# A change to a kernel

A Trainium2 kernel in raw Bass. Each change is traced through the code before it is run; then its result is given, and at the end why.

## The inputs

From the reference program:

~~~python
D_MODEL = 1024
BATCH = 1
SEQ = 512
DEPTH = 2
GRID_W = 64
CTX_LEN = 256
HEAD_DIM = 64
N_GROUPS = 4
MIX_WIDTH = D_MODEL
GROUP_WIDTH = MIX_WIDTH // N_GROUPS
GROUP_HEADS = GROUP_WIDTH // HEAD_DIM
Q_BLOCK = 128
ROPE_THETA = 10000.0
NORM_EPS = 1e-6
NEG_INF = -1e30
GQA_KV_HEADS = 2
MLA_Q_RANK = D_MODEL // 4
MLA_KV_RANK = D_MODEL // 8
MLA_NOPE_DIM = 64
MLA_ROPE_DIM = 32
MLA_V_DIM = GROUP_WIDTH // GROUP_HEADS
RWKV_DECAY_LORA = 64
RWKV_ICLR_LORA = 64
RWKV_GATE_LORA = 160
RWKV_GN_EPS = 64e-5
SWA_KV_HEADS = 2
WINDOW = 128
D_FF = 4 * D_MODEL
A_COLS = GROUP_WIDTH + 2 * GQA_KV_HEADS * HEAD_DIM
B_COLS = MLA_Q_RANK + MLA_KV_RANK + MLA_ROPE_DIM
C_COLS = 3 * GROUP_WIDTH + RWKV_DECAY_LORA + RWKV_ICLR_LORA + RWKV_GATE_LORA
D_COLS = GROUP_WIDTH + 2 * SWA_KV_HEADS * HEAD_DIM
IN_COLS = A_COLS + B_COLS + C_COLS + D_COLS
IN_CUTS = (A_COLS, A_COLS + B_COLS, A_COLS + B_COLS + C_COLS)
kernel_name = 'hybrid_parallel_group_flow_block'
~~~

The reference program's inputs, by name, type and shape:

~~~text
x: float32 [1, 512, 1024]
c: float32 [1, 1024]
ctx: float32 [1, 256, 1024]
c_ctx: float32 [1024]
w_mod: float32 [2, 1024, 6144]
b_mod: float32 [2, 6144]
g_pre_mix: float32 [2, 1024]
g_post_mix: float32 [2, 1024]
g_pre_mlp: float32 [2, 1024]
g_post_mlp: float32 [2, 1024]
w_in: float32 [2, 1024, 2496]
gqa_q_norm: float32 [2, 64]
gqa_k_norm: float32 [2, 64]
mla_q_norm: float32 [2, 256]
mla_kv_norm: float32 [2, 128]
mla_w_uq: float32 [2, 256, 384]
mla_w_ukv: float32 [2, 128, 512]
rwkv_mu: float32 [2, 1056]
rwkv_w0: float32 [2, 2, 256]
rwkv_w2: float32 [2, 2, 64, 256]
rwkv_a0: float32 [2, 2, 256]
rwkv_a2: float32 [2, 2, 64, 256]
rwkv_k_k: float32 [2, 2, 256]
rwkv_k_a: float32 [2, 2, 256]
rwkv_r_k: float32 [2, 4, 64]
rwkv_g2: float32 [2, 160, 256]
rwkv_ln_w: float32 [2, 256]
rwkv_ln_b: float32 [2, 256]
swa_sink: float32 [2, 4]
w_out: float32 [2, 1024, 1024]
w_mlp1: float32 [2, 1024, 4096]
w_mlp2: float32 [2, 4096, 1024]
~~~

## The kernel

This version passes the check below. Parts that the changes do not touch are left out, as marked.

~~~python
from contextlib import ExitStack
import concourse.bass as bass
from concourse import mybir
import numpy as np
ALU = mybir.AluOpType
ACT = mybir.ActivationFunctionType
AX = mybir.AxisListType
F32 = mybir.dt.float32
BF16 = mybir.dt.bfloat16
F32R = mybir.dt.float32r
ds = bass.ds
P = 128
DM = 1024
KT = DM // P
LAT = 512
CTX = 256
TOK = LAT + CTX
NBL, NBC = LAT // P, CTX // P
NB = NBL + NBC
DEPTH = 2
NZ = 20
NMOD = 48
SLOTS = 4
SLAB = 1024
FFG = 4
F_IN = NMOD // SLOTS
F_OUT = F_IN + NZ // SLOTS
F_MLP = F_OUT + KT // SLOTS
FILLS = F_MLP + 2 * FFG * KT // SLOTS
T_OUT = NZ // SLOTS
T_MLP = T_OUT + KT // SLOTS
TILES = T_MLP + 2 * FFG * KT // SLOTS
EPS = 1e-6
GN_EPS = 64e-5
DECAY = 0.6065306597126334
CH = 64
LEVELS = (2, 4, 8, 16, 32)
NEG = -1e30
A_Q, A_K, A_V, D_Q, D_K, D_V, C_Q, C_KV = 0, 2, 3, 4, 6, 7, 8, 10
R_R, R_K, R_V, R_WA, R_GL, R_MISC = 11, 13, 15, 17, 18, 19
PC = {}
# ... lines 42 to 47 left out
NPC = _at
K_ID, K_ONES, K_BD, K_ROT64, K_ROT96 = range(5)
NKF = 5
MASKS_DIR = 2 + 2 + len(LEVELS)
NKM = 2 * MASKS_DIR
W_QB, W_KB, W_VB, W_VA, W_VD = 0, 3072, 6144, 7680, 8448
W_ROPE, W_WMASK, W_UQ, W_UKV = 9472, 11520, 13056, 13824
W_P, W_PT, W_QT = 14336, 15872, 17408
W_U, W_KD, W_G, W_LN = 0, 0, 3072, 17920
W_SCR, SCR = 4608, 6144
W_W2A2, W_G2A, W_G2B, W_SMASK, W_SG, W_A, W_RN = 6400, 7424, 7680, 7936, 8704, 11776, 14848
W_ST = W_SCR + 2 * SCR
WORK = 18432
W_HI, W_LO, W_SPLIT = 0, KT * TOK, 14336
def backbone(nc, xT_d, cT_d, pcol_d, constf_d, constm_d, rope_d, wmask_d, wmod_d, win_d, wout_d, w1_d, w2_d,
             uq_d, ukv_d, w2a2_d, g2_d, ln_d, smask_d, out_d):
    with ExitStack() as ctx:
        place = {}
        def sb(name, cols, dt=F32):
            place[name] = nc.sbuf_base
            return ctx.enter_context(nc.sbuf_tensor(name, [P, cols], dt))
        def sem(name):
            return ctx.enter_context(nc.semaphore(name))
        xT = sb("xT", KT * TOK)
# ... lines 72 to 76 left out
        kf = sb("kf", NKF * P)
# ... lines 78 to 86 left out
        ps = ctx.enter_context(nc.psum_tensor("ps", [P, 4096], F32))
        xv = xT[:, :].rearrange("p (k t) -> p k t", k=KT)
# ... lines 89 to 92 left out
        ident, ones, bd = (kf[:, k * P:(k + 1) * P] for k in (K_ID, K_ONES, K_BD))
# ... lines 94 to 96 left out
        def wv(at, *dims):
            n = int(np.prod(dims))
            if len(dims) == 1:
                return work[:, at:at + n]
            if len(dims) == 2:
                return work[:, at:at + n].rearrange("p (a b) -> p a b", a=dims[0])
            return work[:, at:at + n].rearrange("p (a b c) -> p a b c", a=dims[0], b=dims[1])
# ... lines 104 to 114 left out
        def parts(name, over, at, cols):
            return nc.alloc_sbuf_tensor_at(name, [P, cols], F32R, offset=place[over] + 4 * at)
# ... lines 117 to 128 left out
        sq = zv[:, KT:2 * KT, :]
        NS, RS = 3400, 2560
        rs = ps[:, RS:RS + TOK]
        rcol = small[:, 80:80 + NB]
        AS, ASPREAD = 2900, (1024, 2048, 0, 3072, 1024)
        KS, BONUS = 3844, 3900
# ... lines 135 to 143 left out
        G = []
# ... lines 145 to 161 left out
        def mask(g, k, n=1):
            o = (g * MASKS_DIR + k) * P
            return km[:, o:o + n * P]
        s_const = sem("s_const")
        s_x = sem("s_x")
# ... lines 167 to 176 left out
        s_sq = sem("s_sq")
# ... lines 178 to 185 left out
        s_xup = sem("s_xup")
# ... lines 187 to 189 left out
        s_dve = sem("s_dve")
# ... lines 191 to 228 left out
        s_ksp = sem("s_ksp")
        s_kkn = sem("s_kkn")
        s_prep = sem("s_prep")
        s_bonin = sem("s_bonin")
        s_bonps = sem("s_bonps")
        s_bon = sem("s_bon")
        def pair(name):
            return [sem(f"{name}{g}") for g in range(2)]
# ... lines 237 to 250 left out
        def streams(l):
            return ((NBL, 0), (NBC, NBL)) if l < DEPTH - 1 else ((NBL, 0),)
        SQ = 3 * KT
        SCAN = ((NBC, NBL), (NBL, 0))
        def segs(l, mixed):
            if l == DEPTH - 1 and mixed:
                return ((0, 0, LAT),)
            return ((0, 0, LAT), (1, LAT, TOK))
        class Chain:
            def __init__(self, eng, s):
                self.eng, self.s, self.n, self.i, self.per, self.mark = eng, s, 0, None, 0, 0
            def link(self, ins):
                ins.then_inc(self.s, 1)
                self.n += 1
                if self.i is None:
                    self.eng.wait_ge(self.s, self.n)
                else:
                    self.eng.wait_ge(self.s, self.i * self.per + self.n)
            def enter(self, i, per):
                self.i, self.per, self.mark = i, per, self.n
            def leave(self, trips):
                assert self.n - self.mark == self.per, (self.n - self.mark, self.per)
                self.n = self.mark + trips * self.per
                self.i = None
        ROPES = [("kr", R_MISC)] + [(64, tile) for tile in (A_Q, A_Q + 1, A_K, D_Q, D_Q + 1, D_K)] + [("q", h) for h in range(4)]
        HEADS = [(h, h // 2, slice(64 * (h % 2), 64 * (h % 2) + 64)) for h in range(4)]
        def own_half(o, half):
            return ps[:, o:o + 512].rearrange("p (f c) -> p f c", f=2)[:, :, half * 192:half * 192 + 64]
        block = ctx.enter_context(nc.Block())
        @block.sync
        def _(sp):
            sp.dma_start(cT[:, :], cT_d).then_inc(s_const, 16)
            sp.dma_start(pcol[:, :].rearrange("p (l n) -> p l n", l=DEPTH),
                         pcol_d.rearrange("l p n -> p l n")).then_inc(s_const, 16)
            sp.dma_start(kf[:, :], constf_d).then_inc(s_const, 16)
            used = [0]
            def stream(src, first, n):
                with sp.Fori(0, n // SLOTS) as i:
                    for q in range(SLOTS):
                        sp.wait_ge(s_used[q], 1 + used[0] + i)
                        sp.dma_start(slab[:, q * SLAB:(q + 1) * SLAB],
                                     src[ds(first + i * SLOTS + q, 1), :, :].rearrange("a p n -> (a p) n")
                                     ).then_inc(s_slab[q], 16)
                used[0] += n // SLOTS
            for l in range(DEPTH):
                stream(wmod_d, l * NMOD, NMOD // 2)
                if l == 0:
                    for k in range(KT):
                        sp.dma_start(xv[:, k, :], xT_d[:, k, :]).then_inc(s_x, 16)
                stream(wmod_d, l * NMOD + NMOD // 2, NMOD // 2)
                if l == 0:
                    sp.dma_start(zT[:, 0:NKM * P], constm_d).then_inc(s_maskraw, 16)
                stream(win_d, l * NZ, NZ)
                stream(wout_d, l * KT, KT)
                with sp.Fori(0, FFG) as i:
                    for half, src in ((0, w1_d), (1, w2_d)):
                        for k in range(KT):
                            q = k % SLOTS
                            sp.wait_ge(s_used[q], 1 + i * 4 + (used[0] + 2 * half + k // SLOTS))
                            sp.dma_start(slab[:, q * SLAB:(q + 1) * SLAB],
                                         src[ds(i * KT + (l * FFG * KT + k), 1), :, :].rearrange("a p n -> (a p) n")
                                         ).then_inc(s_slab[q], 16)
                used[0] += 4 * FFG
            sp.wait_ge(s_xup, DEPTH * 2 * KT)
            sp.dma_start(out_d, xv[:, :, 0:LAT]).then_inc(s_out, 16)
            sp.wait_ge(s_out, 16)
        @block.gpsimd
        def _(pool):
# ... lines 319 to 322 left out
            def split(q, fill, tile, hi_done=None):
                src = slab[:, q * SLAB:(q + 1) * SLAB]
                if hi_done is None:
                    pool.wait_ge(s_slab[q], (fill + 1) * 16)
                    pool.wait_ge(s_tile[(q - 2) % SLOTS], tile + (2 if q >= 2 else 1))
                    pool.sem_inc(s_sawslab, 1)
                    ch.link(pool.tensor_copy(whi[q % 2], src))
                else:
                    pool.wait_ge(s_whi, hi_done)
                pool.tensor_tensor(wlo[q % 2], src, whi[q % 2], ALU.subtract).then_inc(s_used[q], 1)
            def splits(n, per, fill, tile, hi=None):
                with pool.Fori(0, n) as i:
                    ch.enter(i, per * SLOTS if hi is None else per * SLOTS // 2)
                    for j in range(per):
                        for q in range(SLOTS):
                            k = j * SLOTS + q - KT
                            done = None if hi is None or k < 0 else i * KT + (hi + k + 1)
                            split(q, i * per + (fill + j), i * per + (tile + j), done)
                    ch.leave(n)
            for l in range(DEPTH):
                pool.wait_ge(s_modT, l + 1)
                for dst, src in ((rope, rope_d), (wmask, wmask_d), (uq, uq_d[l]), (ukv, ukv_d[l])):
# ... lines 345 to 383 left out
                for n, b0 in SCAN:
                    with pool.Fori(0, n) as i:
# ... lines 386 to 396 left out
                        for g in range(2):
# ... lines 398 to 400 left out
                            ch.link(pool.tensor_tensor(
                                r["tt"], r["abr"][:, :, 0:P],
                                mask(g, 3).unsqueeze(1).to_broadcast([P, 4, P]), ALU.mult))
                            pool.tensor_tensor(r["tt"], r["tt"], ident.unsqueeze(1).to_broadcast([P, 4, P]),
                                               ALU.add).then_inc(s_tti[g], 1)
                        ch.leave(n)
# ... lines 407 to 409 left out
                splits(FFG, 4, FILLS * l + F_MLP, TILES * l + T_MLP, FFG * KT * l)
                t = TOK if l < DEPTH - 1 else LAT
                for k in range(1, KT):
                    pool.wait_ge(s_sq, SQ * l + 2 * KT + k + 1)
                    ins = pool.tensor_tensor(sq[:, 0, 0:t], sq[:, 0, 0:t], sq[:, k, 0:t], ALU.add)
                    if k < KT - 1:
                        ch.link(ins)
                ins.then_inc(s_acc, 1)
        @block.scalar
        def _(act):
            nc_ = nc.scalar
            def par(l, name, k=0):
                return pcol[:, l * NPC + PC[name] + k:l * NPC + PC[name] + k + 1]
            act.wait_ge(s_const, 48)
            nc_.activation(silu[:, :], cT[:, :], ACT.Sigmoid).then_inc(s_silu, 1)
            def squares(l, which, src):
                t = TOK if which == 0 or l < DEPTH - 1 else LAT
                for k in range(KT):
                    if which == 0 and l == 0:
                        act.wait_ge(s_x, 16 * KT)
                    elif which == 0:
                        act.wait_ge(s_xup, 16 * l - 8 + k + 1)
                    elif which == 2:
                        act.wait_ge(s_xup, 16 * l + k + 1)
                    else:
                        act.wait_ge(s_ev2, 1 + 32 * l + 24 + k + 1)
                    nc_.activation(sq[:, k, 0:t], src[:, k, 0:t], ACT.Square).then_inc(s_sq, 1)
            def root(n, nb):
                act.wait_ge(s_ssq, n + 1)
                nc_.activation(rcol[:, 0:nb], ps[:, NS:NS + nb], ACT.Sqrt, scale=1.0 / DM,
                               bias=eps[:, 0:1]).then_inc(s_rt, 1)
            def first_parts(l, which):
                for k in range(KT):
                    act.wait_ge(s_xn, 16 * l + 4 * which + k + 1)
                    if which == 0:
                        ins = nc_.activation(pre_hi[0][:, k, :], hv[:, k, :], ACT.Copy)
                    else:
                        for s, a, b in segs(l, True):
                            ins = nc_.activation(pre_hi[2][:, k, a:b], hv[:, k, a:b], ACT.Identity,
                                                 bias=mv[:, 24 + k, s:s + 1])
                    ins.then_inc(s_h, 1)
            for l in range(DEPTH):
                def modulation(first):
                    with act.Fori(0, 6) as i:
                        act.wait_ge(s_used[3], 1 + i + (FILLS * l + first + 1))
                        nc_.activation(work[0:2, ds(i * 512 + first * 512, 512)], ps[0:2, 3584:4096],
                                       ACT.Copy).then_inc(s_modrow, 1)
                modulation(0)
                squares(l, 0, xv)
                root(4 * l, NB)
                modulation(6)
                first_parts(l, 0)
                act.wait_ge(s_masks, 1)
                with act.Fori(0, NZ // SLOTS) as i:
                    for q in range(SLOTS):
                        act.wait_ge(s_tile[q], 1 + i + (TILES * l + 1))
                        nc_.activation(zT[:, ds(i * (SLOTS * TOK) + q * TOK, TOK)],
                                       ps[:, (q % 2) * 1024:(q % 2) * 1024 + TOK], ACT.Copy).then_inc(s_ev, 1)
                act.wait_ge(s_ev, 1 + 60 * l + NZ)
                for n, tile in enumerate((A_Q, A_Q + 1, A_K, C_Q, C_Q + 1, C_KV)):
                    nc_.activation(work[:, n * TOK:(n + 1) * TOK], zv[:, tile, :], ACT.Square).then_inc(s_psq, 1)
# ... lines 471 to 474 left out
                for n in range(12):
                    act.wait_ge(s_pair, 12 * l + n + 1)
                    o = (n % 2) * 3072
                    if n == 0:
                        ins = nc_.activation(wv(W_VA, TOK), ps[:, o:o + TOK], ACT.Copy)
                    elif n == 1:
                        nc_.activation(wv(W_VD + P, LAT), ps[:, o:o + LAT], ACT.Copy)
                        ins = nc_.activation(wv(W_VD + 6 * P, CTX), ps[:, o + LAT:o + TOK], ACT.Copy)
                    elif n < 6:
                        ins = nc_.activation(qB[0:96, n - 2, :], ps[0:96, o:o + TOK], ACT.Copy)
                    elif n < 10:
                        ins = nc_.activation(kB[0:64, n - 6, :], ps[0:64, o:o + TOK], ACT.Copy)
                    elif n == 10:
                        ins = nc_.activation(wv(W_VB, 1024), ps[:, o:o + 1024], ACT.Copy)
                    else:
# ... lines 490 to 495 left out
                for n, b0 in streams(l):
                    nk = NB if b0 == 0 else NBC
                    with act.Fori(0, n) as i:
# ... lines 499 to 507 left out
                        def exps(h):
                            act.wait_ge(s_nm, it * 12 + (h + 1))
                            masked = h >= 8 and b0 == 0
                            w = 640 if masked else nk * P
                            if h >= 2:
                                act.wait_ge(s_T, it * 12 + (h - 1))
                            src = prob[:, h % 2, 0:w] if masked else ps[:, (h % 2) * 1024:(h % 2) * 1024 + w]
                            nc_.activation(prob[:, h % 2, 0:w], src, ACT.Exp, bias=small[:, h:h + 1],
                                           accum_out=small[:, 16 + h:17 + h]).then_inc(s_P, 1)
                            if h >= 8:
                                nc_.activation(small[:, 32 + h:33 + h], par(l, "sink", h - 8), ACT.Exp,
                                               bias=small[:, h:h + 1]).then_inc(s_es, 1)
                        def turned(h):
                            act.wait_ge(s_T, it * 12 + (h + 1))
                            if h >= 2:
                                act.wait_ge(s_O, it * 12 + (h - 1))
                            w = LAT if nk == NB else P
                            nc_.activation(probT[:, h % 2, 0:w], ps[:, 2048:2048 + w], ACT.Copy).then_inc(s_pta, 1)
# ... lines 526 to 565 left out
                for n, b0 in SCAN:
# ... lines 567 to 620 left out
                    step0 = step0 + n
                nbk = NB if l < DEPTH - 1 else NBL
                act.wait_ge(s_rout, 2 * l + 1)
                nc_.activation(small[:, 48:48 + 4 * nbk], small[:, 48:48 + 4 * nbk], ACT.Sqrt).then_inc(s_rt, 1)
                for f in range(KT):
                    act.wait_ge(s_ot, KT * l + f + 1)
                    t = nbk * P
                    nc_.activation(o_hi[:, f, 0:t], ps[:, (f % 2) * 1024:(f % 2) * 1024 + t], ACT.Copy).then_inc(s_ote, 1)
                t = TOK if l < DEPTH - 1 else LAT
                with act.Fori(0, KT // SLOTS) as i:
                    for q in range(SLOTS):
# ... lines 632 to 635 left out
                root(4 * l + 1, nbk)
                squares(l, 2, xv)
                root(4 * l + 2, nbk)
                first_parts(l, 2)
                with act.Fori(0, FFG) as i:
                    def second_weights(k):
                        q = k % SLOTS
                        act.wait_ge(s_slab[q], i * 64 + 16 * (FILLS * l + F_MLP + 2 + k // SLOTS + 1))
                        act.wait_ge(s_tile[(q - 2) % SLOTS], 1 + i * 4 + (TILES * l + T_MLP + 2 + (k - 2) // SLOTS + 1))
                        nc_.activation(whi[q % 2], slab[:, q * SLAB:(q + 1) * SLAB], ACT.Copy).then_inc(s_whi, 1)
# ... lines 646 to 652 left out
                    for k in range(2, KT):
                        second_weights(k)
                squares(l, 3, yT)
                root(4 * l + 3, nbk)
        @block.vector
        def _(dve):
            ch = Chain(dve, s_dve)
            V = nc.vector
            def pars(l, name, n, k=0):
                return pcol[:, l * NPC + PC[name] + k:l * NPC + PC[name] + k + n]
# ... lines 663 to 665 left out
            def gn_roots(n):
                return n // 4 + (1 if n % 4 else 0)
            def add_square(l, which, k, t):
                if which == 1:
                    dve.wait_ge(s_ev, 1 + 60 * l + NZ + k + 1)
                else:
                    dve.wait_ge(s_sq, SQ * l + (which // 2) * KT + k + 1)
                ins = V.tensor_tensor(sq[:, 0, 0:t], sq[:, 0, 0:t], sq[:, k, 0:t], ALU.add)
                if k < KT - 1:
                    ch.link(ins)
                else:
                    ins.then_inc(s_acc, 1)
            def inverse_root(n, t):
                dve.wait_ge(s_rt, n + 1 + gn_roots(n))
                V.reciprocal(rcol[:, 0:t // P], rcol[:, 0:t // P]).then_inc(s_rec, 1)
                dve.wait_ge(s_rs, n + 1)
            def before_mixer(l):
                for k in range(KT + 1):
                    if k < KT:
                        for s, a, b in segs(l, False):
                            ins = V.tensor_scalar(hv[:, k, a:b], hv[:, k, a:b], gv[:, 0, k, s:s + 1], mv[:, k, s:s + 1],
                                                  ALU.mult, ALU.add)
                        ins.then_inc(s_xn, 1)
                    if k:
                        dve.wait_ge(s_h, 16 * l + k)
                        V.tensor_tensor(pre_lo[:, k - 1, :], hv[:, k - 1, :], pre_hi[0][:, k - 1, :],
                                        ALU.subtract).then_inc(s_hlo, 1)
            def before_mlp(l):
                inverse_root(4 * l + 2, TOK if l < DEPTH - 1 else LAT)
                for k in range(KT + 1):
                    if k < KT:
                        for s, a, b in segs(l, True):
                            ins = V.scalar_tensor_tensor(out=hv[:, k, a:b], in0=xv[:, k, a:b], scalar=gv[:, 2, k, s:s + 1],
                                                         in1=rs[:, a:b], op0=ALU.mult, op1=ALU.mult)
                        ins.then_inc(s_xn, 1)
# ... lines 701 to 707 left out
            def post(l, which):
                t = TOK if l < DEPTH - 1 else LAT
                inverse_root(4 * l + which, t)
                for k in range(KT + 2):
                    if k < KT:
                        ch.link(V.tensor_tensor(yT[:, k, 0:t], yT[:, k, 0:t], rs[:, 0:t], ALU.mult))
                        for s, a, b in segs(l, True):
                            ins = V.scalar_tensor_tensor(out=xv[:, k, a:b], in0=yT[:, k, a:b],
                                                         scalar=gv[:, which, k, s:s + 1],
                                                         in1=xv[:, k, a:b], op0=ALU.mult, op1=ALU.add)
                        ins.then_inc(s_xup, 1)
                    if k >= 3:
                        if which == 1:
                            add_square(l, 2, k - 2, t)
                        elif l < DEPTH - 1:
                            add_square(l + 1, 0, k - 2, t)
            for l in range(DEPTH):
                if l == 0:
                    for k in range(1, KT):
                        add_square(l, 0, k, TOK)
                inverse_root(4 * l, TOK)
                for k in range(KT):
                    ins = V.tensor_tensor(hv[:, k, :], xv[:, k, :], rs, ALU.mult)
                ch.link(ins)
                if l == 0:
                    dve.wait_ge(s_maskraw, 16)
                    V.tensor_copy(km[:, :], zT[:, 0:NKM * P]).then_inc(s_masks, 1)
                dve.wait_ge(s_modps, l + 1)
                if l:
                    dve.wait_ge(s_h, 16)
                ch.link(V.tensor_tensor(mv, ps[:, 3584:3584 + 2 * NMOD].rearrange("p (k s) -> p k s", s=2),
                                        pars(l, "b_mod", NMOD).unsqueeze(2).to_broadcast([P, NMOD, 2]), ALU.add))
                for n, (name, part, plus) in enumerate((("g_pre_mix", 8, 1), ("g_post_mix", 16, 0),
                                                        ("g_pre_mlp", 32, 1), ("g_post_mlp", 40, 0))):
# ... lines 742 to 762 left out
                for n, (where, tile) in enumerate(ROPES):
                    p = 96 if where != 64 else P
                    tab = 2 if where != 64 else 0
                    x = qB[0:p, tile, 0:LAT] if where == "q" else zv[0:p, tile, 0:LAT]
                    dst = zv[:, D_V, P:P + LAT] if tile == D_K and where == 64 else x
                    o = 1024 + (n % 4) * 512
                    tmp = work[0:p, W_PT + (n % 2) * LAT:W_PT + (n % 2) * LAT + LAT]
                    dve.wait_ge(s_rot, 11 * l + n + 1)
                    V.tensor_tensor(tmp, ps[0:p, o:o + LAT], rope[0:p, tab + 1, :], ALU.mult)
                    ch.link(V.tensor_tensor(x, x, rope[0:p, tab, :], ALU.mult))
                    if tile == D_K and where == 64:
                        dve.wait_ge(s_pair, 12 * l + 2)
                    V.tensor_tensor(dst, x, tmp, ALU.add).then_inc(s_roped, 1)
# ... lines 776 to 780 left out
                for n, b0 in streams(l):
                    nk = NB if b0 == 0 else NBC
                    win = b0 == 0
                    with dve.Fori(0, n) as i:
                        it = i + (l * NB + b0)
                        ch.enter(i, (8 if win else 4) + 12 + 4)
                        def peak(h):
                            dve.wait_ge(s_S, 1 + it * 12 + (h + 1))
                            o = (h % 2) * 1024
                            src = ps[:, o:o + nk * P]
                            if h >= 8 and win:
                                dve.wait_ge(s_T, it * 12 + (h - 1))
                                V.tensor_tensor(prob[:, h % 2, 0:384], ps[:, o:o + 384],
# ... lines 794 to 803 left out
                        def turned(h):
                            dve.wait_ge(s_T, it * 12 + (h + 1))
                            if h >= 2:
                                dve.wait_ge(s_O, it * 12 + (h - 1))
                            a = LAT if win else P
                            n_ = P if h >= 8 or not win else CTX
                            V.tensor_copy(probT[:, h % 2, a:a + n_], ps[:, 2560:2560 + n_]).then_inc(s_ptd, 1)
                        def normed(h):
# ... lines 812 to 839 left out
                for n in range(4):
                    dve.wait_ge(s_ksp, 4 * l + n + 1)
                    o = 2048 + (n % 2) * 1024
                    V.scalar_tensor_tensor(out=nkk[:, n, :], in0=nkk[:, n, :], scalar=-1.0, in1=ps[:, o:o + TOK],
                                           op0=ALU.mult, op1=ALU.mult).then_inc(s_kkn, 1)
                dve.wait_ge(s_kkn, 4 * (l + 1))
                for n in range(4):
                    dve.wait_ge(s_rpe, 12 * l + n + 3)
# ... lines 848 to 875 left out
                for n, b0 in SCAN:
# ... lines 877 to 943 left out
                    step0 = step0 + n
                nbk = NB if l < DEPTH - 1 else NBL
                for g in range(2):
                    dve.wait_ge(s_ye[g], 1 + NB * (l + 1))
# ... lines 948 to 975 left out
                V.tensor_tensor(mix[:, 0:nbk, 512:768], y, gtok[:, 0:nbk, :], ALU.mult).then_inc(s_rout, 1)
                t = TOK if l < DEPTH - 1 else LAT
                for f in range(KT):
                    dve.wait_ge(s_ote, KT * l + f + 1)
                    V.tensor_tensor(o_lo[:, f, 0:t], ps[:, (f % 2) * 1024:(f % 2) * 1024 + t], o_hi[:, f, 0:t],
                                    ALU.subtract).then_inc(s_otl, 1)
                for k in range(1, KT):
                    add_square(l, 1, k, t)
                post(l, 1)
                before_mlp(l)
# ... lines 986 to 1005 left out
        def _(pe):
            def mm(out, lhsT, rhs, start=True, stop=True):
                return pe.matmul(out, lhsT, rhs, start=start, stop=stop)
            fills = [0]
            def product(hi, lo, o, q, fill, t, ready=None):
                pe.wait_ge(s_used[q], fill + 2)
                for a, b in ((0, LAT), (LAT, TOK)) if t == TOK else ((0, LAT),):
                    out = ps[:, o + a:o + b]
                    for k in range(KT):
                        if ready is not None and a == 0:
                            pe.wait_ge(ready[0], ready[1] + k)
                        w1, w2 = (w[q % 2][:, k * P:(k + 1) * P] for w in (whi, wlo))
                        mm(out, w1, hi[:, k, a:b], k == 0, False)
                        mm(out, w1, lo[:, k, a:b], False, False)
                        ins = mm(out, w2, hi[:, k, a:b], False, k == KT - 1)
                return ins
            def ssq(l, which):
                n = 4 * l + which
                nb = NB if which == 0 or l < DEPTH - 1 else NBL
                pe.wait_ge(s_acc, n + 1)
                for b in range(nb):
                    ins = mm(ps[:, NS + b:NS + b + 1], sq[:, 0, b * P:(b + 1) * P], ones[:, 0:1])
                ins.then_inc(s_ssq, 1)
                pe.wait_ge(s_rec, n + 1)
                for b in range(nb):
                    ins = mm(ps[:, RS + b * P:RS + (b + 1) * P], rcol[:, b:b + 1].to_broadcast([P, P]), ident)
                ins.then_inc(s_rs, 1)
            def spread_heads(o, col):
                for j in range(2):
                    ins = mm(ps[64 * j:64 * j + 64, o:o + P], small[:, col + j:col + j + 1].to_broadcast([P, 64]), ident)
                return ins
            pe.wait_ge(s_silu, 2)
            pe.wait_ge(s_const, 48)
            for l in range(DEPTH):
                t = TOK if l < DEPTH - 1 else LAT
                nbk = t // P
                def modulation(first):
                    with pe.Fori(0, 6) as i:
                        pe.wait_ge(s_modrow, 1 + i + (12 * l + first))
                        for q in range(SLOTS):
                            pe.wait_ge(s_slab[q], i * 16 + 16 * (fills[0] + 1))
                            for j in range(2):
                                k = 2 * q + j
                                ins = mm(ps[0:2, 3584:4096], silu[:, 2 * k:2 * k + 2],
                                         slab[:, q * SLAB + j * 512:q * SLAB + (j + 1) * 512], k == 0, k == KT - 1)
                            ins.then_inc(s_used[q], 1)
                    fills[0] += 6
                modulation(0)
                ssq(l, 0)
                modulation(6)
                pe.wait_ge(s_modrow, 1 + 12 * (l + 1))
                for m in range(NMOD):
                    ins = pe.transpose(ps[:, 3584 + 2 * m:3586 + 2 * m], work[0:2, m * P:(m + 1) * P], ident[0:2, 0:2])
                ins.then_inc(s_modps, 1)
                with pe.Fori(0, NZ // SLOTS) as i:
                    for q in range(SLOTS):
                        tile = i * SLOTS + (60 * l + q)
                        if l or q >= 2:
                            pe.wait_ge(s_ev, 1 + tile - 1)
                        else:
                            pe.wait_ge(s_ev, 1 + i * SLOTS)
                        ins = product(pre_hi[0], pre_lo, (q % 2) * 1024, q, i + fills[0], TOK,
                                      (s_hlo, 16 * l + 1) if q == 0 else None)
                        ins.then_inc(s_tile[q], 1)
                fills[0] += NZ // SLOTS
                pe.wait_ge(s_ev, 1 + 60 * l + NZ)
                def turn(n, tile):
                    o = (n % 2) * 3072
                    for b in range(NB):
                        ins = pe.transpose(ps[:, o + b * P:o + (b + 1) * P], zv[:, tile, b * P:(b + 1) * P], ident)
                    ins.then_inc(s_pair, 1)
                def latent(n):
# ... lines 1078 to 1092 left out
                def rotate(n):
                    where, tile = ROPES[n]
                    o = 1024 + (n % 4) * 512
                    if n >= 4:
                        pe.wait_ge(s_roped, 11 * l + n - 3)
                    if where == 64:
                        ins = mm(ps[:, o:o + LAT], rot64, zv[:, tile, 0:LAT])
                    else:
                        x = qB[0:96, tile, 0:LAT] if where == "q" else zv[0:96, tile, 0:LAT]
                        ins = mm(ps[0:96, o:o + LAT], rot96, x)
                    ins.then_inc(s_rot, 1)
# ... lines 1104 to 1117 left out
                for n, o in enumerate(ASPREAD):
# ... lines 1119 to 1124 left out
                    for b in range(NB):
                        if n < 3:
                            ins = spread_heads(o + b * P, 12 * n + 2 * b)
                        else:
                            r = small[:, 18 + 6 * n + b:19 + 6 * n + b].to_broadcast([P, P])
                            ins = mm(ps[:, o + b * P:o + (b + 1) * P], r, ident)
                    ins.then_inc(s_psp, 1)
                pe.wait_ge(s_pn, 6 * (l + 1))
                for n in range(7):
                    rotate(n)
                pe.wait_ge(s_atab, 64 * (l + 1))
                pe.wait_ge(s_pn, 6 * (l + 1))
                for n in range(2, 12):
                    latent(n)
                for n in range(7, 11):
                    rotate(n)
                pe.wait_ge(s_paire, 12 * (l + 1))
                pe.wait_ge(s_roped, 11 * (l + 1))
                pe.wait_ge(s_krc, l + 1)
                pe.wait_ge(s_pads, 2 * (l + 1))
                pe.wait_ge(s_qz, l + 1)
                for n, b0 in streams(l):
                    win = b0 == 0
                    nk = NB if win else NBC
                    with pe.Fori(0, n) as i:
                        it = i + (l * NB + b0)
                        def scores(h):
                            if h >= 2:
                                pe.wait_ge(s_P, 1 + it * 12 + (h - 1))
                            else:
# ... lines 1155 to 1159 left out
                            else:
                                rows = slice(0, P)
                                q = (qa, None, qd)[grp][:, hh, :]
                                k = zv[:, (A_K, None, D_K)[grp], :]
                            if win and grp == 2:
                                if hh == 0:
                                    pe.wait_ge(s_kw, i + (NBL * l + 1))
                                mm(ps[:, o:o + 384], q, kwin[rows, :])
                            elif win:
                                mm(ps[:, o:o + LAT], q, k[rows, 0:LAT])
                            oc = o + LAT if win else o
                            mm(ps[:, oc:oc + CTX], q, k[rows, LAT:TOK]).then_inc(s_S, 1)
                        def turns(h):
                            pe.wait_ge(s_P, 1 + it * 12 + (h + 1))
                            pe.wait_ge(s_pta, 1 + it * 12 + h)
                            pe.wait_ge(s_ptd, 1 + it * 12 + h)
                            for b in range(5 if win and h >= 8 else nk):
                                c = 2048 + b * (P if win else 512)
                                ins = pe.transpose(ps[:, c:c + P],
                                                   prob[:, h % 2, b * P:(b + 1) * P], ident)
                            ins.then_inc(s_T, 1)
                        def output(h):
# ... lines 1182 to 1187 left out
                            kb = list(range(NB)) if win else list(range(NBL, NB))
                            if grp == 2 and win:
                                kb = [0, 1, 2, NBL, NBL + 1]
                            for j, b in enumerate(kb):
                                if grp == 0:
                                    v = vA[:, b, :]
                                elif grp == 1:
                                    v = vB[:, b, (hh // 2) * P:(hh // 2) * P + P]
                                elif win and j < 3:
                                    v = work[:, ds(i * P + (W_VD + j * P), P)]
                                else:
# ... lines 1199 to 1212 left out
                for n in range(12):
# ... lines 1214 to 1216 left out
                    if n < 2:
                        for b in range(NB):
                            ins = pe.transpose(ps[:, o + b * P:o + (b + 1) * P], zv[:, R_V + n, b * P:(b + 1) * P], ident)
                    elif n < 10:
                        if n == 2:
                            pe.wait_ge(s_gate, 2 * l + 1)
                            pe.wait_ge(s_rtab, 64 * (l + 1))
                        c = (512 if n < 6 else 0) + ((n - 2) % 4) * P
                        for a, b in ((0, LAT), (LAT, TOK)):
                            ins = mm(ps[:, o + a:o + b], w2a2[:, c:c + P], zv[:, R_WA, a:b])
                    else:
                        for b in (range(4) if n == 10 else range(4, 6)):
                            c = o + (b % 4) * 256
                            mm(ps[:, c:c + 256], zv[:, R_GL, b * P:(b + 1) * P], g2a, True, False)
                            ins = mm(ps[:, c:c + 256], zv[0:32, R_MISC, b * P:(b + 1) * P], g2b, False, True)
                    ins.then_inc(s_rp, 1)
                    if n == 1:
                        pe.wait_ge(s_kkq, 4 * (l + 1))
                        for m in range(4):
                            for b in range(NB):
                                c = KS + 12 * m + 2 * b
                                ins = mm(ps[:, c:c + 2], rn[:, m, b * P:(b + 1) * P], bd[:, 0:P:64])
                        ins.then_inc(s_kks, 1)
                    if n == 3:
                        pe.wait_ge(s_krec, l + 1)
                        for m in range(4):
                            if m >= 2:
                                pe.wait_ge(s_kkn, 4 * l + m - 1)
                            for b in range(NB):
                                ins = spread_heads(2048 + (m % 2) * 1024 + b * P, 12 * m + 2 * b)
                            ins.then_inc(s_ksp, 1)
                pe.wait_ge(s_gate, 2 * l + 2)
                pe.wait_ge(s_kkn, 4 * (l + 1))
                for b in range(NB):
                    for f in range(2):
                        ins = mm(ps[:, BONUS + b * 4 + 2 * f:BONUS + 2 + b * 4 + 2 * f], bonus_in[:, f, b * P:(b + 1) * P],
                                 bd[:, 0:P:64])
                ins.then_inc(s_bonps, 1)
                pe.wait_ge(s_bon, l + 1)
                pe.wait_ge(s_prep, 5 * l + 5)
                step0 = NB * l
                for n, b0 in SCAN:
                    with pe.Fori(0, n) as i:
                        it = i + step0
                        for g in range(2):
                            r, o = G[g], g * 2048
                            pe.wait_ge(s_AR[g], 1 + it + 1)
                            pe.wait_ge(s_BK[g], 1 + it + 1)
                            pe.wait_ge(s_ye[g], 1 + it)
                            pe.wait_ge(s_Sn[g], 1 + it * 2)
                            for f in range(2):
                                ins = mm(ps[:, o + 512 * f:o + 512 * f + 512], r["bt"][:, f, :],
                                         r["ar"][:, 2 * f:2 * f + 2, :, :].rearrange("p h j t -> p (h j t)"))
                            ins.then_inc(s_pre[g], 1)
                            for f in range(2):
                                ins = mm(ps[:, o + 1024 + 512 * f:o + 1536 + 512 * f], r["kt"][:, f, :],
                                         r["ar"][:, 2 * f:2 * f + 2, :, :].rearrange("p h j t -> p (h j t)"))
                            ins.then_inc(s_pre[g], 1)
                        for g in range(2):
                            r, o = G[g], g * 2048
                            pe.wait_ge(s_msk[g], it * 3 + 1)
                            for j, src in enumerate([r["ar"][:, h, 0, :] for h in range(4)] +
                                                    [r[x][:, f, :] for x in ("bt", "kt") for f in range(2)]):
                                ins = pe.transpose(ps[:, o + j * P:o + (j + 1) * P], src, ident)
                            ins.then_inc(s_pre[g], 1)
                            pe.wait_ge(s_msk[g], it * 3 + 2)
# ... lines 1283 to 1286 left out
                        for j in range(last + 1):
                            for g in range(2):
# ... lines 1289 to 1298 left out
                                if j:
                                    for h, f, rows in HEADS:
                                        ins = pe.transpose(ps[:, o + 512 + P * h:o + 512 + P * (h + 1)],
                                                           r["t"][:, h, :], ident)
                                    ins.then_inc(s_Tt[g], 1)
                            for g in range(2):
# ... lines 1305 to 1360 left out
                                ins.then_inc(s_dS[g], 1)
                        for g in range(2):
                            r, o = G[g], g * 2048
                            for h, f, rows in HEADS:
                                out = ps[:, o + 1024 + P * h:o + 1024 + P * (h + 1)]
                                two = [P, 2, 64]
                                mm(out, r["ar"][:, h, 1, :], st[g][:, f, :, :].rearrange("p s i -> p (s i)"), True, False)
                                mm(out, r["abr"][:, h, P:256], r["u"][:, h, :].unsqueeze(1).to_broadcast(two), False, False)
                                ins = mm(out, r["akr"][:, h, P:256],
                                         r["vs"][:, 64 * h:64 * h + 64].unsqueeze(1).to_broadcast(two), False, True)
                            ins.then_inc(s_y[g], 1)
                    step0 = step0 + n
                pe.wait_ge(s_rout, 2 * (l + 1))
                for g in range(2):
                    pe.wait_ge(s_Sn[g], 1 + 2 * NB * (l + 1))
                for f in range(KT):
                    if f >= 2:
                        pe.wait_ge(s_otl, KT * l + f - 1)
                    for b in range(nbk):
                        ins = pe.transpose(ps[:, (f % 2) * 1024 + b * P:(f % 2) * 1024 + (b + 1) * P],
                                           mix[:, b, f * P:(f + 1) * P], ident)
                    ins.then_inc(s_ot, 1)
                pe.wait_ge(s_otl, KT * (l + 1))
                with pe.Fori(0, KT // SLOTS) as i:
                    for q in range(SLOTS):
                        pe.wait_ge(s_ev, 1 + i * SLOTS + (60 * l + NZ + q - 1))
                        product(o_hi, o_lo, (q % 2) * 1024, q, i + fills[0], t).then_inc(s_tile[q], 1)
                fills[0] += KT // SLOTS
                ssq(l, 1)
                ssq(l, 2)
                with pe.Fori(0, FFG) as i:
                    for k in range(KT):
                        q = k % SLOTS
                        pe.wait_ge(s_ev, 1 + i * KT + (60 * l + NZ + KT + k - 1))
                        product(pre_hi[2], pre_lo, (k % 2) * 1024, q, i * 4 + (fills[0] + k // SLOTS), t,
                                (s_hlo, 16 * l + 9) if k == 0 else None).then_inc(s_tile[q], 1)
                    for k in range(KT):
                        q = k % SLOTS
                        if k >= 2:
                            pe.wait_ge(s_ev2, 1 + i * KT + (32 * l + k - 1))
                        else:
                            pe.wait_ge(s_ev2, 1 + i * KT + 32 * l)
# ... lines 1403 to 1406 left out
def constants():
    kf = np.zeros((NKF, P, P), np.float32)
    kf[K_ID] = np.eye(P)
    kf[K_ONES] = 1.0
    kf[K_BD, 0:64, 0:64] = kf[K_BD, 64:, 64:] = 1.0
    inv = {d: (np.float32(10000.0) ** (-np.arange(d // 4, dtype=np.float32) / np.float32(d // 4))).astype(np.float32)
           for d in (64, 32)}
    t = np.arange(LAT)
    place = ((t // 64).astype(np.float32), (t % 64).astype(np.float32))
    def rotation(dim, base, size, matrix, cos, sin):
        n = dim // 4
        for part in range(2):
            ang = place[part][None, :] * inv[dim][:, None]
            for half in range(2):
                at = base + part * 2 * n + half * n
                other = base + part * 2 * n + (1 - half) * n
                cos[at:at + n] = np.cos(ang)
                sin[at:at + n] = np.sin(ang)
                for j in range(n):
                    matrix[other + j, at + j] = -1.0 if half == 0 else 1.0
    rope = np.zeros((4, P, LAT), np.float32)
    rope[2] = 1.0
    for base in (0, 64):
        rotation(64, base, P, kf[K_ROT64], rope[0], rope[1])
    rotation(32, 64, 96, kf[K_ROT96], rope[2], rope[3])
    row, col = np.arange(P)[:, None], np.arange(P)[None, :]
    same = (row // CH) == (col // CH)
    km = []
    for g in range(2):
        before = (lambda a, b: a < b) if g == 0 else (lambda a, b: a > b)
# ... lines 1437 to 1449 left out
    smask[:, ::CH] = 0.0
    return (kf.transpose(1, 0, 2).reshape(P, -1), km.transpose(1, 0, 2).reshape(P, -1),
            rope.transpose(1, 0, 2), wmask.transpose(1, 0, 2), smask)
def kernel(**inputs):
# ... lines 1454 to 1456 left out
    L = DEPTH
    def tiles(v):
        return v.reshape(L, -1, P).transpose(0, 2, 1)
    def slabs(w):
        n = w.shape[2] // P
        return w.reshape(L, KT, P, n, P).transpose(0, 3, 2, 1, 4).reshape(L * n, P, KT * P)
# ... lines 1463 to 1469 left out
    mu = np.concatenate([a["rwkv_mu"], np.zeros((L, 96), np.float32)], axis=1)
    mod = a["w_mod"].reshape(L, SLOTS, 2, P, 12, 512).transpose(0, 4, 1, 3, 2, 5).reshape(L * NMOD, P, 1024)
    pcol = np.concatenate([
        tiles(a["b_mod"]), tiles(a["g_pre_mix"]), tiles(a["g_post_mix"]), tiles(a["g_pre_mlp"]), tiles(a["g_post_mlp"]),
        tiles(np.tile(a["gqa_q_norm"], (1, 2))), tiles(np.tile(a["gqa_k_norm"], (1, 2))), tiles(a["mla_q_norm"]),
        tiles(a["mla_kv_norm"]), tiles(mu), tiles(a["rwkv_w0"].reshape(L, -1)), tiles(a["rwkv_a0"].reshape(L, -1)),
        tiles(a["rwkv_k_k"].reshape(L, -1)), tiles(a["rwkv_k_a"].reshape(L, -1)), tiles(a["rwkv_r_k"].reshape(L, -1)),
        np.broadcast_to(a["swa_sink"][:, None, :], (L, P, 4))], axis=2)
    kf, km, rope, wmask, smask = constants()
    g2 = np.zeros((L, P, 512), np.float32)
    g2[:, :, 0:256] = a["rwkv_g2"][:, 0:P]
# ... lines 1481 to 1498 left out
    args = [nc.dram_tensor(f"{k}_dram", v.shape, mybir.dt.from_np(v.dtype), kind="ExternalInput").ap() for k, v in data.items()]
    args.append(nc.dram_tensor("out_dram", (P, KT, LAT), F32, kind="ExternalOutput").ap())
# ... lines 1501 to 1505 left out
~~~

## The check

Each version is built for the chip and then run in the instruction-level simulator with its race detector on. The run must end, and the outputs must be finite and agree with the reference within bounds. A version can fail by a data race, a semaphore race, a deadlock, NaN or inf, wrong values, a read of memory that it has not written, or a refusal by the build. The simulator fills memory that was never written with NaN and refuses most reads of bytes that still belong to an earlier tile.

## Change 1, to the kernel above

~~~diff
--- before.py
+++ after.py
@@ -293,11 +293,11 @@
                                      ).then_inc(s_slab[q], 16)
                 used[0] += n // SLOTS
             for l in range(DEPTH):
-                stream(wmod_d, l * NMOD, NMOD // 2)
+                stream(wmod_d, l * NMOD, NMOD // 4)
                 if l == 0:
                     for k in range(KT):
                         sp.dma_start(xv[:, k, :], xT_d[:, k, :]).then_inc(s_x, 16)
-                stream(wmod_d, l * NMOD + NMOD // 2, NMOD // 2)
+                stream(wmod_d, l * NMOD + NMOD // 4, 3 * NMOD // 4)
                 if l == 0:
                     sp.dma_start(zT[:, 0:NKM * P], constm_d).then_inc(s_maskraw, 16)
                 stream(win_d, l * NZ, NZ)
@@ -423,13 +423,9 @@
             act.wait_ge(s_const, 48)
             nc_.activation(silu[:, :], cT[:, :], ACT.Sigmoid).then_inc(s_silu, 1)
             def squares(l, which, src):
-                t = TOK if which == 0 or l < DEPTH - 1 else LAT
+                t = TOK if l < DEPTH - 1 else LAT
                 for k in range(KT):
-                    if which == 0 and l == 0:
-                        act.wait_ge(s_x, 16 * KT)
-                    elif which == 0:
-                        act.wait_ge(s_xup, 16 * l - 8 + k + 1)
-                    elif which == 2:
+                    if which == 2:
                         act.wait_ge(s_xup, 16 * l + k + 1)
                     else:
                         act.wait_ge(s_ev2, 1 + 32 * l + 24 + k + 1)
@@ -455,7 +451,6 @@
                         nc_.activation(work[0:2, ds(i * 512 + first * 512, 512)], ps[0:2, 3584:4096],
                                        ACT.Copy).then_inc(s_modrow, 1)
                 modulation(0)
-                squares(l, 0, xv)
                 root(4 * l, NB)
                 modulation(6)
                 first_parts(l, 0)
@@ -675,6 +670,11 @@
                     ch.link(ins)
                 else:
                     ins.then_inc(s_acc, 1)
+            def squares(l):
+                for k in range(KT):
+                    V.tensor_tensor(sq[:, k, :], xv[:, k, :], xv[:, k, :], ALU.mult).then_inc(s_sq, 1)
+                for k in range(1, KT):
+                    add_square(l, 0, k, TOK)
             def inverse_root(n, t):
                 dve.wait_ge(s_rt, n + 1 + gn_roots(n))
                 V.reciprocal(rcol[:, 0:t // P], rcol[:, 0:t // P]).then_inc(s_rec, 1)
@@ -719,12 +719,12 @@
                     if k >= 3:
                         if which == 1:
                             add_square(l, 2, k - 2, t)
-                        elif l < DEPTH - 1:
-                            add_square(l + 1, 0, k - 2, t)
             for l in range(DEPTH):
                 if l == 0:
-                    for k in range(1, KT):
-                        add_square(l, 0, k, TOK)
+                    dve.wait_ge(s_x, 16 * KT)
+                else:
+                    dve.wait_ge(s_xup, 16 * l)
+                squares(l)
                 inverse_root(4 * l, TOK)
                 for k in range(KT):
                     ins = V.tensor_tensor(hv[:, k, :], xv[:, k, :], rs, ALU.mult)
@@ -1030,6 +1030,9 @@
                 for b in range(nb):
                     ins = mm(ps[:, RS + b * P:RS + (b + 1) * P], rcol[:, b:b + 1].to_broadcast([P, P]), ident)
                 ins.then_inc(s_rs, 1)
+            def keep_clock(o, n):
+                for _ in range(n):
+                    mm(ps[:, o:o + 512], ident, kf[:, 0:512])
             def spread_heads(o, col):
                 for j in range(2):
                     ins = mm(ps[64 * j:64 * j + 64, o:o + P], small[:, col + j:col + j + 1].to_broadcast([P, 64]), ident)
@@ -1057,6 +1060,7 @@
                 for m in range(NMOD):
                     ins = pe.transpose(ps[:, 3584 + 2 * m:3586 + 2 * m], work[0:2, m * P:(m + 1) * P], ident[0:2, 0:2])
                 ins.then_inc(s_modps, 1)
+                keep_clock(0, 11)
                 with pe.Fori(0, NZ // SLOTS) as i:
                     for q in range(SLOTS):
                         tile = i * SLOTS + (60 * l + q)
@@ -1139,6 +1143,7 @@
                 for n in range(7, 11):
                     rotate(n)
                 pe.wait_ge(s_paire, 12 * (l + 1))
+                keep_clock(0, 7)
                 pe.wait_ge(s_roped, 11 * (l + 1))
                 pe.wait_ge(s_krc, l + 1)
                 pe.wait_ge(s_pads, 2 * (l + 1))
@@ -1231,6 +1236,7 @@
                             ins = mm(ps[:, c:c + 256], zv[0:32, R_MISC, b * P:(b + 1) * P], g2b, False, True)
                     ins.then_inc(s_rp, 1)
                     if n == 1:
+                        keep_clock(2048, 3)
                         pe.wait_ge(s_kkq, 4 * (l + 1))
                         for m in range(4):
                             for b in range(NB):
@@ -1245,19 +1251,22 @@
                             for b in range(NB):
                                 ins = spread_heads(2048 + (m % 2) * 1024 + b * P, 12 * m + 2 * b)
                             ins.then_inc(s_ksp, 1)
+                pe.wait_ge(s_kkn, 4 * (l + 1))
+                keep_clock(2048, 6)
                 pe.wait_ge(s_gate, 2 * l + 2)
-                pe.wait_ge(s_kkn, 4 * (l + 1))
                 for b in range(NB):
                     for f in range(2):
                         ins = mm(ps[:, BONUS + b * 4 + 2 * f:BONUS + 2 + b * 4 + 2 * f], bonus_in[:, f, b * P:(b + 1) * P],
                                  bd[:, 0:P:64])
                 ins.then_inc(s_bonps, 1)
+                keep_clock(2048, 2)
                 pe.wait_ge(s_bon, l + 1)
                 pe.wait_ge(s_prep, 5 * l + 5)
                 step0 = NB * l
                 for n, b0 in SCAN:
                     with pe.Fori(0, n) as i:
                         it = i + step0
+                        keep_clock(0, 3)
                         for g in range(2):
                             r, o = G[g], g * 2048
                             pe.wait_ge(s_AR[g], 1 + it + 1)
@@ -1370,6 +1379,7 @@
                                          r["vs"][:, 64 * h:64 * h + 64].unsqueeze(1).to_broadcast(two), False, True)
                             ins.then_inc(s_y[g], 1)
                     step0 = step0 + n
+                keep_clock(0, 20 if l < DEPTH - 1 else 14)
                 pe.wait_ge(s_rout, 2 * (l + 1))
                 for g in range(2):
                     pe.wait_ge(s_Sn[g], 1 + 2 * NB * (l + 1))
@@ -1387,6 +1397,7 @@
                         product(o_hi, o_lo, (q % 2) * 1024, q, i + fills[0], t).then_inc(s_tile[q], 1)
                 fills[0] += KT // SLOTS
                 ssq(l, 1)
+                keep_clock(0, 22 if l < DEPTH - 1 else 15)
                 ssq(l, 2)
                 with pe.Fori(0, FFG) as i:
                     for k in range(KT):
~~~

### Trace

1. The diff in order.
   - `sync`: the `wmod_d` stream is cut 12 + 36 tiles instead of 24 + 24. It touches `slab`, `s_used`, `s_slab`, and the position of the `xT_d` loads.
   - `scalar`: `squares` loses case `which == 0`, and its call goes.
   - `vector`: a new `squares(l)` writes `sq` and increments `s_sq`. `post` loses the next-layer `add_square`. The layer head waits on `s_x` or `s_xup`.
   - `tensor`: `keep_clock(o, n)` is added, writing one bank. The calls use bank 0 (offset 0) or bank 4 (offset 2048): after `s_modps`, after the `s_paire` wait, at `n == 1` of the RWKV loop, after `s_kkn`, after `s_bonps`, at the head of each scan trip, after the scan, and after `ssq(l, 1)`. The `s_kkn` wait moves ahead of `s_gate`.

2. Stream counts. `NMOD // 4` = 12 gives 3 trips, and `3 * NMOD // 4` = 36 gives 9, so `used[0]` grows by 12 as before (6 + 6). The second start is `l*48 + 12`, which is where the first stopped. First trip: tile 0. Trip 3: tile 12. Last: tiles 44 to 47. The `s_used` waits run on through 1, 4 and 12 unchanged. `modulation(0)` needs 6 fills, and `sp` goes on after the x loads without waiting on anything except slab use. No cycle arises.

3. Who loads `xv` before the new read? Eight DMAs add 16 each to `s_x`, and Vector waits for `16 * KT` = 128, the full total. At l = 1 it waits for `s_xup` = 16. Layer 0 gives 8 from `post(0, 1)` and 8 from `post(0, 3)`, so 16 is the full total.

4. `s_sq` now has two incrementing engines. Can a wait be met by the wrong one? At l = 0 Vector gives 1 to 8. ACT's `which == 2` starts after an `s_xup` increment, which Vector issues after `inverse_root(1, ...)`, far behind the first eight. ACT gives 9 to 16, then 17 to 24 for `which == 3`. Pool waits for 18 to 24. Vector's next eight, 25 to 32, follow `inverse_root(3, ...)`, whose chain runs through Pool's `s_acc`, PE and ACT. The increments are totally ordered. Layer 1 waits `24 + k + 1`, matching.

5. Same-engine hazards in `squares`. The Trainium skill's Vector page says a read after a write on that engine needs a semaphore. `add_square(l, 0, 1, TOK)` waits for `s_sq` at 2, covering planes 0 and 1. For k = 2 to 7 the wait is k + 1, and the running sum in plane 0 passes through `ch.link`. The last add increments `s_acc`, as before. All operands are F32 SBUF, 768 elements wide, legal for Vector.

6. Does `sq` overlap anything live? `sq` begins at column 8*768 = 6144, and the mask load covers `NKM * P` = 18*128 = 2304. At l = 1 the last former reader is PE in `ssq(0, 3)`, and Vector has waited for `s_rs`. Former writes by ACT could start as soon as `s_xup` reached 9; the new writes start later on the engine that reads. `s_acc` stays at four increments per layer.

7. ACT lost its `s_x` and `s_xup` waits. `root(4*l, NB)` waits for `s_ssq` = 4l + 1, which follows Vector's squares and PE's sums. `first_parts` waits for `s_xn`. Neither reads `xv` directly. The removed waits are covered.

8. Operands of `keep_clock`: `ident` is [128,128], `kf[:, 0:512]` lies inside 640 columns, and both are F32 and loaded under `s_const` = 48, which PE waits for. The output is 512 fp32, exactly one bank. Start and stop are both true, so it clears only that bank's written bits. An open group in the bank would be spoiled, but every call stands between complete groups, and the next use of bank 0 or 4 starts a new group or is a transpose.

9. Call after `s_modps`, bank 0. `ssq(l, 0)` has passed, so at l = 1 the previous feed-forward result was evacuated, squared and summed. The modulation values sit in bank 7 and `rs` in banks 5 and 6. Vector's reads there do not meet bank 0.

10. Call after `s_paire` = 12(l+1). `latent` results use offset 0 or 3072, and the last one at 0 is n = 10, which ACT has evacuated. `ROPES` outputs use banks 2 to 5, so Vector's unfinished rotary reads are elsewhere. The spread at offset 0 was covered by `s_pn`.

11. Calls on bank 4. At `n == 1`, attention's transposes at 2048 were read by ACT's `turned`. Does PE pass that read? `output` is partly left out; but the transposes of head h already wait for `s_pta` at h, and the passing code's next use at `n == 3` writes 2048 too. Its `s_krec` wait could supply order, so that comparison alone proves nothing. Ordinary use of `probT` in `output` needs ACT's copy finished, and output of the last head precedes this loop; the exact wait is unseen. After the loop, `s_kkn` = 4(l+1) comes before the six matmuls, so Vector's reads of 2048 and 3072 are over. The bonus read is in bank 7, so the two matmuls after `s_bonps` are apart from it.

12. Scan head, bank 0. On the first trip `s_gate`, `s_kkn`, `s_bon` and `s_prep` have been passed, so gate results are evacuated. On trip i = 1 the call stands before `pe.wait_ge(s_ye[g], 1 + it)` and `pe.wait_ge(s_Sn[g], 1 + it * 2)`. Is something still reading bank 0? The y result of group 0 is at 1024 to 1535, bank 2, so ACT or Vector reading y cannot meet bank 0. The transposed pieces at 0 to 1023 feed later matmuls and must be evacuated before `s_dS`. A remaining candidate is the state increment, whose bank is set in lines 1305 to 1360, left out. If it were bank 0, the state update could overlap `keep_clock(0, 3)`, because its wait comes afterwards. `s_Sn` is also waited for because `st` is read.

13. After the scan, `keep_clock(0, 20)` precedes `s_rout` and `s_Sn`, the same open question on the last trip; group 1 lives in banks 4 to 7. The printed lines show no bank-0 reader alive at that point. The skill's PSUM page warns that any two engines on one bank and quadrant collide, so this question decides between a pass and a race.

14. After `ssq(l, 1)`, bank 0: the projection tiles were evacuated before `s_acc`, since `add_square(l, 1, k, t)` waits for `s_ev` up to the eighth tile. Vector's `post` reads `rs` in banks 5 and 6 only. This call is closed.

15. Weighing. The semaphore arithmetic, the moved squares and the stream split all close. The riskiest new access is the bank 0 write at the scan head and end, ahead of the `s_Sn` wait. Printed lines place y in bank 2 and show no bank 0 reader there, while the state increment's bank is unseen. The forecast is a pass, with a PSUM race as the main alternative.

Verdict before the run: it passes the check (chance of passing: 66 in 100).

### Result

The version passed the check.

## Why change 1 passed

A near version failed with a data race:

~~~text
RaceCondition: Single-core race (core 0)
READ(xT) without proper synchronization with prior op WRITE(xT) which is DVE instruction #1108, but this READ is only synchronized with DVE instructions through #1107.
Prior Instruction I-5323 : DVE TensorScalarPtr wait:S[s_dve]>=320 out=[dt.float32@xT_set+5376:[[6144, 128], [1, 512]]] in=[dt.float32@zT_set+5376:[[15360, 128], [1, 512]], dt.float32@gain_set+62:[[64, 128], [1, 1]], dt.float32@xT_set+5376:[[6144, 128], [1, 512]]] op0=AluOpType.mult reverse0=False op1=AluOpType.add reverse1=False apply_transpose=False is_tensor_scalar_addr=False is_scalar_tensor_tensor=True is_tensor_tensor_scan=False negate_second_output=False 
[cut]
~~~

From that version to this one:

~~~diff
--- before.py
+++ after.py
@@ -723,4 +723,6 @@
                 if l == 0:
                     dve.wait_ge(s_x, 16 * KT)
+                else:
+                    dve.wait_ge(s_xup, 16 * l)
                 squares(l)
                 inverse_root(4 * l, TOK)
~~~

The easiest place to break was Vector's new read of `xv`. Before the change, layer 1's squares ran on ACT behind `s_xup`. Now `V.tensor_tensor(sq[:, k, :], xv[:, k, :], xv[:, k, :], ALU.mult)` reads planes that the same engine wrote in `post(0, 3)`. In that loop `ch.link` of trip k + 1 waits after the `xv` writes of trip k, so planes 0 to 6 are covered. Plane 7 has no later link.

The near version's message names exactly that plane. The output offset 5376 is 7 * 768, and gain offset 62 is 3*16 + 7*2, so the write is `post`, `which` 3, k 7, segment 0. It waits `s_dve>=320`, the last link. The read, likely the k = 7 square, is ordered only through #1107, while the write is #1108.

`dve.wait_ge(s_xup, 16 * l)` supplies the missing order. At l = 1 it waits for 16, and the sixteenth increment sits on plane 7's last segment, the write after #1108. The rule comes from the message and agrees with the Trainium skill's Vector page: program order does not make a same-engine read after a write safe. That page also measured that one intervening Vector operation removes the stale read, and seven squares stand before this one, so harm to the near version on a chip is doubtful and not run.

The trace in hindsight. The forecast was right. Step 3 decided the case: it counted `s_xup` to 8 + 8 = 16 and so closed the near version's fault, though it did not say that plane 7 alone depends on that wait. Step 5 stated the same-engine rule but applied it to `sq` only. Steps 11, 12 and 13 rested on left-out lines: the order of `output`, and the bank of the state increment in the scan. The pass settles in the simulator that the bank 4 writes at `n == 1` and the bank 0 writes ahead of `s_Sn` meet no unordered access. It does not settle bank collisions on a chip, which are not run.

To carry over. When a read moves onto the engine that produced the data, check that a completion wait or an explicit drain covers the last write of the producing loop; a chained wait that stands before the write in each trip covers only the earlier trips' writes.
